# A change to a kernel

A Trainium2 kernel in raw Bass. Each change is traced through the code before it is run; then its result is given, and at the end why.

## The inputs

From the reference program:

~~~python
D_MODEL = 1024
BATCH = 1
SEQ = 256
DEPTH = 2
N_MIXERS = 2
ATT_HEADS = 16
ATT_HEAD_DIM = D_MODEL // ATT_HEADS
MOBA_BLOCK = 256
MOBA_TOPK = 3
MOBA_Q_CHUNK = 64
RET_HEADS = 4
RET_KEY_DIM = D_MODEL // RET_HEADS
RET_VAL_DIM = 2 * RET_KEY_DIM
RET_CHUNK = 128
FFN_DIM = 2816
CONV_WIDTH = 3
LN_EPS = 1e-5
GN_EPS = 1e-5
DEEPNORM_ALPHA = (2.0 * DEPTH) ** 0.25
DEEPNORM_BETA = (8.0 * DEPTH) ** -0.25
N_ATT_LAYERS = (DEPTH + 1) // 2
N_RET_LAYERS = DEPTH // 2
NEG_INF = -1e30
kernel_name = "moba_retnet_interleaved_deepnorm_convffn"
_drawn_inputs = setup_inputs
def setup_inputs(seed: int = 0) -> dict:
    key = jax.random.key(seed)
    ks = jax.random.split(key, 16)
    f32 = jnp.float32
    D, F = D_MODEL, FFN_DIM
    ret_in = 2 * RET_HEADS * RET_KEY_DIM + 2 * RET_HEADS * RET_VAL_DIM
    ret_v = RET_HEADS * RET_VAL_DIM
    def nrm(k, shape, fan_in, scale=1.0):
        return jax.random.normal(k, shape, f32) * (fan_in ** -0.5) * scale
    return {
        "x": jax.random.normal(ks[0], (BATCH, SEQ, D), f32),
        "att_w_in": nrm(ks[1], (N_ATT_LAYERS, D, 3 * D), D),
        "att_w_out": nrm(ks[2], (N_ATT_LAYERS, D, D), D, DEEPNORM_BETA),
        "ret_w_in": nrm(ks[3], (N_RET_LAYERS, D, ret_in), D),
        "ret_w_out": nrm(ks[4], (N_RET_LAYERS, ret_v, D), ret_v, DEEPNORM_BETA),
        "ret_gn_g": 1.0 + 0.02 * jax.random.normal(ks[5], (N_RET_LAYERS, ret_v), f32),
        "ret_gn_b": 0.02 * jax.random.normal(ks[6], (N_RET_LAYERS, ret_v), f32),
        "mix_ln_g": 1.0 + 0.02 * jax.random.normal(ks[7], (DEPTH, D), f32),
        "mix_ln_b": 0.02 * jax.random.normal(ks[8], (DEPTH, D), f32),
        "ffn_ln_g": 1.0 + 0.02 * jax.random.normal(ks[9], (DEPTH, D), f32),
        "ffn_ln_b": 0.02 * jax.random.normal(ks[10], (DEPTH, D), f32),
        "ffn_w_up": nrm(ks[11], (DEPTH, D, 2 * F), D),
        "ffn_conv_w": nrm(ks[12], (DEPTH, CONV_WIDTH, 2 * F), CONV_WIDTH),
        "ffn_conv_b": 0.02 * jax.random.normal(ks[13], (DEPTH, 2 * F), f32),
        "ffn_w_down": nrm(ks[14], (DEPTH, F, D), F, DEEPNORM_BETA),
    }
def setup_inputs(seed=0):
    import zlib
    import numpy as np
    out = dict(_drawn_inputs(seed))
    spreads = {}
    factors = {'ret_gn_g': 8.0, 'ret_gn_b': 8.0, 'ffn_conv_b': 5.871}
    for name, (base, spread) in spreads.items():
        noise = np.random.default_rng([zlib.crc32(name.encode()), seed]).standard_normal(out[name].shape)
        drawn = base * np.exp(spread * noise) if base else spread * noise
        out[name] = __import__('jax').numpy.asarray(drawn.astype(out[name].dtype))
    for name, factor in factors.items():
        out[name] = (out[name] * factor).astype(out[name].dtype)
    return out
~~~

## The kernel

This version passes the check below. Parts that the changes do not touch are left out, as marked.

~~~python
from contextlib import ExitStack
import concourse.bass as bass
from concourse import mybir
F32 = mybir.dt.float32
F32R = mybir.dt.float32r
ALU = mybir.AluOpType
ACT = mybir.ActivationFunctionType
AX_X = mybir.AxisListType.X
P = 128
SEQ = 256
TT = SEQ // P
D = 1024
KD = D // P
HEADS = 16
HD = D // HEADS
QUADS = 4
RH = 4
RK = D // RH
RV = 2 * RK
FFN = 2816
FT = 2 * FFN // P
PAIRS = FFN // 256
UNIT = 2048
RING = 3
HALF = 256
BANK = 512
# ... lines 27 to 30 left out
CAUSAL = P + SEQ
U_ATT = 0
U_ATT_OUT = U_ATT + 3 * QUADS
U_FFN = [U_ATT_OUT + 4, 0]
U_RET = U_FFN[0] + 3 * PAIRS
U_RET_OUT = U_RET + 6 * RH
U_FFN[1] = U_RET_OUT + 8
UNITS = U_FFN[1] + 3 * PAIRS
LAST_UNIT = [U_FFN[0] - 1, U_RET - 1, U_FFN[1] - 1, UNITS - 1]
ACC_ATT, TR_ATT = [[0, 1], [2, 4]], [[5, 6], [7, 3]]
ACC_FFN, TR_FFN = [[0, 1], [2, 3]], [[6, 7], [4, 5]]
ACC_RET, TR_RET = [[1, 6], [4, 5]], [[2, 3], [0, 7]]
TR_IN = [[0, 1], [2, 3]]
def decoder_trunk(nc, x, att_w_in, att_w_out, ret_w_in, ret_w_out, ret_gn_g, ret_gn_b, mix_ln_g,
                  mix_ln_b, ffn_ln_g, ffn_ln_b, ffn_w_up, ffn_conv_w, ffn_conv_b, ffn_w_down, out):
    with ExitStack() as ctx:
        def sb(name, shape, dt=F32):
            return ctx.enter_context(nc.sbuf_tensor(name, shape, dt))
        def sem(name):
            return ctx.enter_context(nc.semaphore(name))
        raw = sb("raw", [P, RING, UNIT])
        whi = sb("whi", [P, RING, UNIT], F32R)
        wlo = sb("wlo", [P, RING, UNIT], F32R)
        xtok = sb("xtok", [P, TT, D])
        xh = sb("xh", [P, KD, SEQ], F32R)
        xl = sb("xl", [P, KD, SEQ], F32R)
        oh = sb("oh", [P, 2 * KD, SEQ], F32R)
        ol = sb("ol", [P, 2 * KD, SEQ], F32R)
        lnp = sb("lnp", [P, 2, 2, D])
        stage = sb("stage", [FT, 8, P])
        gstage = sb("gstage", [2 * KD, 2, P])
        par = sb("par", [P, 8 * FT + 2 * 2 * KD])
        ident = sb("ident", [P, P])
# ... lines 64 to 77 left out
        rstd = sb("rstd", [P, TT])
        qT = sb("qT", [P, 2, SEQ])
        kT = sb("kT", [P, 2, SEQ])
        vt = sb("vt", [P, TT, BANK])
        sc = sb("sc", [P, 2, CAUSAL])
        pt = sb("pt", [P, 2, CAUSAL])
# ... lines 84 to 89 left out
        zf = sb("zf", [P, 2, SEQ])
        zh = sb("zh", [P, 2, 2, SEQ], F32R)
        zl = sb("zl", [P, 2, 2, SEQ], F32R)
        onrm = sb("onrm", [P, TT, RV])
# ... lines 94 to 100 stand in the diff
        hi_done = sem("hi_done")
        lo_done = sem("lo_done")
        used = sem("used")
        stored = sem("stored")
# ... lines 105 to 107 left out
        acc_ready = sem("acc_ready")
# ... lines 109 to 111 left out
        x_ready = sem("x_ready")
        xt_turned = sem("xt_turned")
        xh_ready = sem("xh_ready")
        xl_ready = sem("xl_ready")
# ... lines 116 to 119 left out
        biased = sem("biased")
# ... lines 121 to 125 left out
        pt_ready = sem("pt_ready")
        pv_done = sem("pv_done")
        o_hi = sem("o_hi")
        o_lo = sem("o_lo")
        rq_copied = sem("rq_copied")
        rk_copied = sem("rk_copied")
        rv_copied = [sem(f"rv_copied{m}") for m in range(TT)]
        rs_ready = sem("rs_ready")
        decayed = sem("decayed")
        ro_ready = sem("ro_ready")
# ... lines 136 to 138 left out
        on_ready = sem("on_ready")
        on_turned = sem("on_turned")
        y_ready = sem("y_ready")
        silu_done = sem("silu_done")
        gated = sem("gated")
        ro_hi = sem("ro_hi")
        ro_lo = sem("ro_lo")
        ffn = [{n: sem(f"{n}_{l}") for n in (
            "scaled", "tap1", "taps_done", "gelu_done", "mult_done", "zh_done", "z_ready")}
            for l in range(2)]
        def cols(t, slot):
            return t[:, slot].rearrange("p (k n) -> p k n", k=KD)
        def rows(t, slot):
            return t[:, slot].rearrange("p (k n) -> p k n", k=2)
        def quarter(t, slot):
            return t[:, slot].rearrange("p (k n) -> p k n", k=4)
        def halves(bank):
            return ps[:, bank, :].rearrange("p (j n) -> p j n", j=2)
        def up_bank(part, s):
            return ps[:, 4 + 2 * part + s, 0:SEQ]
        def tap(l, w):
            return (4 * l + w) * FT
# ... lines 161 to 167 stand in the diff
            if not (isinstance(i, int) and c + RING * i < RING):
                sp.wait_ge(lo_done, c + RING * i - RING + 1)
            sp.dma_start(view(raw, s), src).then_inc(loaded[s], 16)
        def split_hi(act, c, i=0):
# ... lines 172 to 178 stand in the diff
        def split_lo(dve, c, i=0):
            if isinstance(i, int) and c + RING * i >= UNITS:
                return
            s = c % RING
            dve.wait_ge(hi_done, c + RING * i + 1)
            nc.vector.tensor_tensor(wlo[:, s], raw[:, s], whi[:, s].bitcast(F32),
                                    ALU.subtract).then_inc(lo_done, 1)
        def products(dst, ah, al, bh, bl, start, stop):
            nc.tensor.matmul(dst, ah, bh, start=start, stop=False)
            nc.tensor.matmul(dst, ah, bl, start=False, stop=False)
            return nc.tensor.matmul(dst, al, bh, start=False, stop=stop)
        def unit_ready(pe, c, i=0):
            pe.wait_ge(lo_done, c + RING * i + 1)
        def feature_tile(dst, c, j, ks=range(KD)):
            h, l = cols(whi, c % RING), cols(wlo, c % RING)
            for k in ks:
                last = products(dst, h[:, k, j * P:(j + 1) * P], l[:, k, j * P:(j + 1) * P],
                                xh[:, k, :], xl[:, k, :], k == 0, k == KD - 1)
            return last
        def out_rows(acc, ah, al, c, m, kk, first, last):
            h, l = rows(whi, c % RING), rows(wlo, c % RING)
            for n in range(2):
                b = slice(n * BANK, (n + 1) * BANK)
                ins = products(ps[:, acc[m][n], :], ah[:, m * P:(m + 1) * P], al[:, m * P:(m + 1) * P],
                               h[:, kk, b], l[:, kk, b], first, last)
            return ins
# ... lines 205 to 207 left out
        def _(sp):
            def in_cols(w, at):
                return w[:, bass.ds(at, 256)].rearrange("(k p) n -> p k n", p=P)
            def in_rows(w, at):
                return w[bass.ds(at, 256), :].rearrange("(k p) n -> p k n", p=P)
# ... lines 213 to 220 stand in the diff
                             ffn_conv_w[l].rearrange("w (f p) -> f w p", p=P)).then_inc(par_loaded, 16)
                sp.dma_start(stage[:, 4 * l + 3, :],
                             ffn_conv_b[l].rearrange("(f p) -> f p", p=P)).then_inc(par_loaded, 16)
            for i, v in enumerate((ret_gn_g, ret_gn_b)):
                sp.dma_start(gstage[:, i, :], v[0].rearrange("(f p) -> f p", p=P)).then_inc(par_loaded, 16)
# ... lines 226 to 232 left out
            def ffn_loads(l):
                u = U_FFN[l]
                load(sp, u, 0, cols, in_cols(ffn_w_up[l], 0))
                load(sp, u + 1, 0, cols, in_cols(ffn_w_up[l], FFN))
                with sp.Fori(1, PAIRS) as i:
                    load(sp, u - 1, i, cols, in_cols(ffn_w_up[l], i * 256))
                    load(sp, u, i, cols, in_cols(ffn_w_up[l], i * 256 + FFN))
# ... lines 240 to 265 stand in the diff
            def step(ins):
                n[0] += 1
                ins.then_inc(const_step, 1)
# ... lines 269 to 318 left out
            def ffn_all(l):
                ffn_pair(ffn[l], 0, 0)
                with pool.Fori(1, PAIRS - 1) as i:
                    ffn_pair(ffn[l], i, 0)
                ffn_pair(ffn[l], PAIRS - 1, 1)
# ... lines 324 to 326 left out
            with pool.Fori(0, RH) as h:
                pool.wait_ge(gvar_ready, h + 1)
                nc.gpsimd.tensor_tensor(rstd[:], veps[:], mhalf[:], ALU.pow).then_inc(grstd_ready, 1)
                pool.wait_ge(ro_hi, h + 1)
                nc.gpsimd.tensor_tensor(ol[:, bass.ds(4 * h, 4), :], ygn[:],
                                        oh[:, bass.ds(4 * h, 4), :].bitcast(F32),
                                        ALU.subtract).then_inc(ro_lo, 1)
            layer_norm(2)
            ffn_all(1)
# ... lines 336 to 343 stand in the diff
                            xh[:, 4 * g:4 * g + 4, m * P:(m + 1) * P],
                            ps[:, tr[m][g], :].rearrange("p (k n) -> p k n", k=4), ACT.Copy
                        ).then_inc(xh_ready, 1)
            def q_copy(t):
                act.wait_ge(used, RING * t + 1)
                if not isinstance(t, int) or t > 0:
                    act.wait_ge(s_ready, 4 * t)
                nc.scalar.activation(qT[:], halves(0), ACT.Copy, scale=HD ** -0.5).then_inc(q_copied, 1)
# ... lines 352 to 354 left out
            def exps(t, h):
                act.wait_ge(max_ready, 4 * t + h + 1)
                for m, (a, b) in enumerate(((0, P), (P, CAUSAL))):
                    last = nc.scalar.activation(sc[:, h % 2, a:b], sc[:, h % 2, a:b], ACT.Exp,
                                                bias=nmax[:, h, m:m + 1], accum_out=rsum[:, h, m:m + 1])
                last.then_inc(exp_ready, 1)
            def pt_copy(t, h):
                act.wait_ge(p_turned, 4 * t + h + 1)
                if h >= 2:
                    act.wait_ge(pv_done, 4 * t + h - 1)
                nc.scalar.activation(pt[:, h % 2, :], ps[:, 5 + h % 2, 0:CAUSAL], ACT.Copy)\
                    .then_inc(pt_ready, 1)
            def out_hi(t, pair):
                act.wait_ge(pv_done, 4 * t + 2 * pair + 2)
                nc.scalar.activation(oh[:, bass.ds(2 * t + pair, 1), :], halves(7)[:, pair:pair + 1, :],
                                     ACT.Copy).then_inc(o_hi, 1)
            def quad(t, core, copies):
                split_hi(act, U_ATT + 2, t)
# ... lines 373 to 393 stand in the diff
            q_copy(0)
            split_hi(act, 4)
            k_copy(0)
            act.wait_ge(par_turned, 1)
            nc.scalar.activation(par[:], ps[:, 7, 0:par.shape[1]], ACT.Copy).then_inc(par_copied, 1)
# ... lines 399 to 427 left out
            def ffn_iter(l, i):
                u = U_FFN[l]
                z_hi(l, i - 1, 0)
                split_hi(act, u + 1, i)
                ffn_conv(l, i, 0, ua)
                split_hi(act, u + 2, i)
                gelu(l, i)
                ffn_conv(l, i, 1, ug)
                split_hi(act, u + 3, i)
            def ffn_all(l):
# ... lines 438 to 442 left out
                with act.Fori(1, PAIRS - 1) as i:
                    ffn_iter(l, i)
                ffn_iter(l, PAIRS - 1)
                z_hi(l, PAIRS - 1, 1)
# ... lines 447 to 485 stand in the diff
                        nc.vector.tensor_tensor(
                            xl[:, ks, ts], ps[:, tr[m][g], :].rearrange("p (k n) -> p k n", k=4),
                            xh[:, ks, ts].bitcast(F32), ALU.subtract).then_inc(xl_ready, 1)
            steps = [0]
            def layer_norm(n, acc):
# ... lines 491 to 496 left out
                for m in range(TT):
# ... lines 498 to 501 left out
                    for c in range(2):
                        half = xtok[:, m, c * BANK:(c + 1) * BANK]
# ... lines 504 to 512 left out
                        .then_inc(var_ready, 1)
                    step(nc.vector.scalar_tensor_tensor(out=xtok[:, m, :], in0=xtok[:, m, :],
                                                        scalar=mv[:, m, 0:1], in1=lnp[:, n % 2, 0, :],
# ... lines 516 to 524 stand in the diff
                if h >= 2:
                    dve.wait_ge(p_turned, g - 1)
                nc.vector.scalar_tensor_tensor(out=sc[:, h % 2, :], in0=dist[:], scalar=slopes[:, bass.ds(g, 1)],
                                               in1=ps[:, score_bank(t, h), 0:CAUSAL], op0=ALU.mult,
                                               op1=ALU.add).then_inc(biased, 1)
                dve.wait_ge(biased, g + 1)
                for m, (a, b) in enumerate(((0, P), (P, CAUSAL))):
                    last = nc.vector.tensor_reduce(nmax[:, h, m:m + 1], sc[:, h % 2, a:b], AX_X, ALU.max,
                                                   negate=True)
                last.then_inc(max_ready, 1)
            def normalise(t, h):
                g = 4 * t + h
                dve.wait_ge(exp_ready, g + 1)
                nc.vector.reciprocal(rinv[:, h, :], rsum[:, h, :]).then_inc(inv_ready, 1)
                dve.wait_ge(inv_ready, g + 1)
                for m, (a, b) in enumerate(((0, P), (P, CAUSAL))):
                    last = nc.vector.tensor_scalar(sc[:, h % 2, a:b], sc[:, h % 2, a:b], rinv[:, h, m:m + 1],
                                                   None, ALU.mult)
                last.then_inc(p_ready, 1)
            def out_lo(t, pair):
                dve.wait_ge(o_hi, 2 * t + pair + 1)
                at = bass.ds(2 * t + pair, 1)
                nc.vector.tensor_tensor(ol[:, at, :], halves(7)[:, pair:pair + 1, :],
                                        oh[:, at, :].bitcast(F32), ALU.subtract).then_inc(o_lo, 1)
            def v_copy(t):
                dve.wait_ge(used, RING * t + 3)
                if not isinstance(t, int) or t > 0:
# ... lines 552 to 565 stand in the diff
                if copies:
# ... lines 567 to 574 stand in the diff
            split_lo(dve, 4)
            v_copy(0)
            dve.wait_ge(const_step, consts["attention"])
# ... lines 578 to 599 left out
            def ffn_iter(l, i):
                u = U_FFN[l]
                split_lo(dve, u + 1, i)
                ffn_taps(l, i, 0, ua)
                split_lo(dve, u + 2, i)
                ffn_taps(l, i, 1, ug)
                split_lo(dve, u + 3, i)
            def ffn_all(l):
# ... lines 608 to 614 left out
                split_lo(dve, U_FFN[l] + 3 * PAIRS + 1)
            ffn_all(0)
            layer_norm(1, ACC_FFN)
# ... lines 618 to 632 stand in the diff
                    nc.vector.bn_stats(st6[:, m, 0, :], ps[:, bank, :]).then_inc(dve_gn, 1)
                st = [st6[:, :, 0, i] for i in range(6)]
                dve.wait_ge(dve_gn, GN_STEPS * h + TT)
                nc.vector.tensor_tensor(gm[:, 0, :], st[1], st[4], ALU.add)
                nc.vector.tensor_tensor(gm[:, 1, :], st[1], st[4], ALU.subtract)
                nc.vector.tensor_tensor(gm[:, 2, :], st[2], st[5], ALU.add).then_inc(dve_gn, 1)
                dve.wait_ge(dve_gn, GN_STEPS * h + TT + 1)
# ... lines 640 to 644 left out
                dve.wait_ge(dve_gn, GN_STEPS * h + TT + 2)
                nc.vector.tensor_tensor(veps[:], gm[:, 3, :], gm[:, 4, :], ALU.add).then_inc(gvar_ready, 1)
                dve.wait_ge(grstd_ready, h + 1)
# ... lines 648 to 657 stand in the diff
            ffn_all(1)
# ... lines 659 to 678 stand in the diff
                ks = range(4 * half, 4 * half + 4)
                if u < 2:
                    last = feature_tile(halves(u)[:, j, :], u, j, ks)
                else:
                    h, l = cols(whi, u), cols(wlo, u)
                    for k in ks:
                        last = products(halves(2)[:, j, :], xh[:, k, j * P:(j + 1) * P],
                                        xl[:, k, j * P:(j + 1) * P], h[:, k, :], l[:, k, :],
                                        k == 0, k == KD - 1)
                if x_ % 4 == 3:
                    last.then_inc(used, 1)
            def head_rows(h):
                return slice(HD * (h % 2), HD * (h % 2) + HD), h // 2
            def score(t, h):
                rs, pair = head_rows(h)
# ... lines 694 to 704 stand in the diff
                                 start=True, stop=True).then_inc(s_ready, 1)
            def turn_p(t, h):
                pe.wait_ge(p_ready, 4 * t + h + 1)
                for b in range(3):
# ... lines 709 to 739 stand in the diff
            for i in range(8):
                nc.tensor.transpose(ps[:, 7, i * FT:(i + 1) * FT], stage[:, i, :], ident[0:FT, 0:FT])
            for i in range(2):
                last = nc.tensor.transpose(ps[:, 7, GN + i * 2 * KD:GN + (i + 1) * 2 * KD], gstage[:, i, :],
                                           ident[0:2 * KD, 0:2 * KD])
            last.then_inc(par_turned, 1)
            pe.wait_ge(par_copied, 1)
            with pe.Fori(1, QUADS) as t:
                for x_ in range(12):
                    core(t - 1, x_)
# ... lines 750 to 858 stand in the diff
def kernel(**inputs):
    import numpy as _np
    import concourse.bacc as _bacc
# ... lines 862 to 876 left out
~~~

## The check

Each version is built for the chip and then run in the instruction-level simulator with its race detector on. The run must end, and the outputs must be finite and agree with the reference within bounds. A version can fail by a data race, a semaphore race, a deadlock, NaN or inf, wrong values, a read of memory that it has not written, or a refusal by the build. The simulator fills memory that was never written with NaN and refuses most reads of bytes that still belong to an earlier tile.

## Change 1, to the kernel above

~~~diff
--- before.py
+++ after.py
@@ -94,7 +94,10 @@
         ygn = sb("ygn", [P, 4, SEQ])
         sg = sb("sg", [P, 4, SEQ])
         ps = ctx.enter_context(nc.psum_tensor("ps", [P, 8, BANK], F32))
-        x_loaded = sem("x_loaded")
+        x_loaded = [sem(f"x_loaded{m}") for m in range(TT)]
+        first_loaded = [sem(f"first_loaded{i}") for i in range(2)]
+        first_hi = sem("first_hi")
+        first_lo = sem("first_lo")
         par_loaded = sem("par_loaded")
         lnp_loaded = [sem(f"lnp_loaded{i}") for i in range(4)]
         loaded = [sem(f"loaded{i}") for i in range(RING)]
@@ -161,7 +164,7 @@
         def up_unit(l, i, part):
             return U_FFN[l] + part if isinstance(i, int) and i == 0 else U_FFN[l] - 1 + part
         def score_bank(t, h):
-            return 3 if isinstance(t, int) and t == QUADS - 1 else 3 + h % 2
+            return (3, 5)[h % 2] if isinstance(t, int) and t == QUADS - 1 else 3 + h % 2
         GN = 8 * FT
         def load(sp, c, i, view, src):
             s = c % RING
@@ -172,7 +175,7 @@
             if isinstance(i, int) and c + RING * i >= UNITS:
                 return
             s = c % RING
-            act.wait_ge(loaded[s], 16 * (c // RING + i + 1))
+            act.wait_ge(loaded[s], 16 * (c // RING + i + (s != 0)))
             if not (isinstance(i, int) and c + RING * i < RING):
                 act.wait_ge(used, c + RING * i - RING + 1)
             nc.scalar.activation(whi[:, s], raw[:, s], ACT.Copy).then_inc(hi_done, 1)
@@ -213,8 +216,13 @@
             def ln_params(slot, n, g, b):
                 for i, v in enumerate((g, b)):
                     sp.dma_start(lnp[:, slot, i, :], v.partition_broadcast(P)).then_inc(lnp_loaded[n], 16)
-            sp.dma_start(xtok[:, :, :], x[0].rearrange("(m p) d -> p m d", p=P)).then_inc(x_loaded, 16)
-            for j in range(3):
+            for m in range(TT):
+                sp.dma_start(xtok[:, m, :], x[0, m * P:(m + 1) * P, :]).then_inc(x_loaded[m], 16)
+            for i in range(2):
+                sp.dma_start(cols(raw, 0)[:, 4 * i:4 * i + 4, :],
+                             att_w_in[0, i * BANK:(i + 1) * BANK, 0:256].rearrange("(k p) n -> p k n", p=P))\
+                  .then_inc(first_loaded[i], 16)
+            for j in range(1, 3):
                 load(sp, j, 0, cols, in_cols(att_w_in[0], j * D))
             for l in range(2):
                 sp.dma_start(stage[:, 4 * l:4 * l + 3, :],
@@ -240,26 +248,28 @@
                     load(sp, u + 1, i, rows, in_rows(ffn_w_down[l], i * 256 - 256))
                 load(sp, u + 3 * PAIRS - 1, 0, rows, in_rows(ffn_w_down[l], FFN - 256))
             ffn_loads(0)
-            sp.wait_ge(x_ready, TT)
+            sp.wait_ge(x_ready, 4)
             ln_params(0, 2, mix_ln_g[1], mix_ln_b[1])
             with sp.Fori(0, RH) as h:
                 for j in range(2):
-                    load(sp, U_RET + j, 2 * h, cols, in_cols(ret_w_in[0], h * RK + j * D))
-                for j in range(2):
-                    load(sp, U_RET + 2 + j, 2 * h, quarter,
+                    load(sp, U_RET + j, 2 * h, quarter,
                          ret_w_in[0][j * BANK:(j + 1) * BANK, bass.ds(h * RV + 2 * D, RV)]
                          .rearrange("(k p) n -> p k n", p=P))
+                for j in range(2):
+                    load(sp, U_RET + 2 + j, 2 * h, cols, in_cols(ret_w_in[0], h * RK + j * D))
                 for j in range(2):
                     load(sp, U_RET + 4 + j, 2 * h, cols, in_cols(ret_w_in[0], h * RV + 4 * D + j * 256))
             for j in range(8):
                 load(sp, U_RET_OUT + j, 0, rows, in_rows(ret_w_out[0], j * 256))
-            sp.wait_ge(x_ready, 2 * TT)
+            sp.wait_ge(x_ready, 8)
             ln_params(1, 3, ffn_ln_g[1], ffn_ln_b[1])
             ffn_loads(1)
             for m in range(TT):
-                sp.wait_ge(x_ready, 3 * TT + m + 1)
-                sp.dma_start(out[0, m * P:(m + 1) * P, :], xtok[:, m, :]).then_inc(stored, 16)
-            sp.wait_ge(stored, 16 * TT)
+                for c in range(2):
+                    sp.wait_ge(x_ready, 12 + 2 * m + c + 1)
+                    b = slice(c * BANK, (c + 1) * BANK)
+                    sp.dma_start(out[0, m * P:(m + 1) * P, b], xtok[:, m, b]).then_inc(stored, 16)
+            sp.wait_ge(stored, 16 * 2 * TT)
         @block.gpsimd
         def _(pool):
             n = [0]
@@ -336,8 +346,8 @@
             layer_norm(3)
         @block.scalar
         def _(act):
-            def turned_hi(n, tr):
-                for m in range(TT):
+            def turned_hi(n, tr, *tiles):
+                for m in tiles or range(TT):
                     for g in range(2):
                         act.wait_ge(xt_turned, 4 * n + 2 * m + g + 1)
                         nc.scalar.activation(
@@ -373,21 +383,27 @@
                 exps(core, 0)
                 exps(core, 1)
                 pt_copy(core, 0)
+                pt_copy(core, 1)
                 split_hi(act, U_ATT + 3, t)
                 exps(core, 2)
-                pt_copy(core, 1)
                 exps(core, 3)
+                out_hi(core, 0)
                 if copies:
                     q_copy(t)
-                pt_copy(core, 2)
-                out_hi(core, 0)
                 split_hi(act, U_ATT + 4, t)
                 if copies:
                     k_copy(t)
+                pt_copy(core, 2)
                 pt_copy(core, 3)
                 out_hi(core, 1)
-            split_hi(act, 0)
-            turned_hi(0, TR_IN)
+            turned_hi(0, TR_IN, 0)
+            for i in range(2):
+                act.wait_ge(first_loaded[i], 16)
+                half = slice(i * UNIT // 2, (i + 1) * UNIT // 2)
+                ins = nc.scalar.activation(whi[:, 0, half], raw[:, 0, half], ACT.Copy)
+                ins.then_inc(hi_done if i else first_hi, 1)
+                if i == 0:
+                    turned_hi(0, TR_IN, 1)
             split_hi(act, 1)
             split_hi(act, 2)
             split_hi(act, 3)
@@ -447,39 +463,51 @@
                 split_hi(act, U_FFN[l] + 3 * PAIRS + 1)
             ffn_all(0)
             turned_hi(2, TR_FFN)
-            with act.Fori(0, RH) as h:
+            def ret_gain(h, banks):
+                act.wait_ge(on_turned, h + 1)
+                act.wait_ge(ro_lo, h + 1)
+                for j in range(4):
+                    nc.scalar.activation(ygn[:, j, :], halves(banks[j // 2])[:, j % 2, :], ACT.Identity,
+                                         bias=par[:, bass.ds(4 * h + (GN + 2 * KD + j), 1)],
+                                         scale=par[:, bass.ds(4 * h + (GN + j), 1)]).then_inc(y_ready, 1)
+            def ret_hi(h):
+                act.wait_ge(gated, h + 1)
+                nc.scalar.activation(oh[:, bass.ds(4 * h, 4), :], ygn[:], ACT.Copy).then_inc(ro_hi, 1)
+            def ret_head(h, before):
                 split_hi(act, U_RET + 2, 2 * h)
                 split_hi(act, U_RET + 3, 2 * h)
-                act.wait_ge(used, U_RET + 6 * h + 1)
+                if before:
+                    ret_gain(h - 1, (4, 5))
+                act.wait_ge(used, U_RET + 6 * h + 2)
+                nc.scalar.activation(vt[:, 0, :], ps[:, 2, :], ACT.Copy).then_inc(rv_copied[0], 1)
+                if before:
+                    ret_hi(h - 1)
+                split_hi(act, U_RET + 4, 2 * h)
+                act.wait_ge(used, U_RET + 6 * h + 3)
                 nc.scalar.activation(qT[:], halves(0), ACT.Copy).then_inc(rq_copied, 1)
-                split_hi(act, U_RET + 4, 2 * h)
-                act.wait_ge(used, U_RET + 6 * h + 2)
-                nc.scalar.activation(kT[:], halves(1), ACT.Copy).then_inc(rk_copied, 1)
                 split_hi(act, U_RET + 5, 2 * h)
                 act.wait_ge(used, U_RET + 6 * h + 4)
-                nc.scalar.activation(vt[:, 0, :], ps[:, 2, :], ACT.Copy).then_inc(rv_copied[0], 1)
+                nc.scalar.activation(kT[:], halves(1), ACT.Copy).then_inc(rk_copied, 1)
                 split_hi(act, U_RET + 6, 2 * h)
                 act.wait_ge(used, U_RET + 6 * h + 5)
                 nc.scalar.activation(sg[:, 0:2, :], halves(4), ACT.Silu).then_inc(silu_done, 1)
                 split_hi(act, U_RET + 7, 2 * h)
                 act.wait_ge(used, U_RET + 6 * h + 6)
                 nc.scalar.activation(sg[:, 2:4, :], halves(5), ACT.Silu).then_inc(silu_done, 1)
-                act.wait_ge(on_turned, h + 1)
-                act.wait_ge(ro_lo, h + 1)
-                for j in range(4):
-                    nc.scalar.activation(ygn[:, j, :], halves(2 + j // 2)[:, j % 2, :], ACT.Identity,
-                                         bias=par[:, bass.ds(4 * h + (GN + 2 * KD + j), 1)],
-                                         scale=par[:, bass.ds(4 * h + (GN + j), 1)]).then_inc(y_ready, 1)
-                act.wait_ge(gated, h + 1)
-                nc.scalar.activation(oh[:, bass.ds(4 * h, 4), :], ygn[:], ACT.Copy).then_inc(ro_hi, 1)
-            for j in range(8):
+            ret_head(0, False)
+            with act.Fori(1, RH) as h:
+                ret_head(h, True)
+            split_hi(act, U_RET_OUT + 2)
+            ret_gain(RH - 1, (2, 3))
+            ret_hi(RH - 1)
+            for j in range(1, 8):
                 split_hi(act, U_RET_OUT + 2 + j)
             turned_hi(3, TR_RET)
             ffn_all(1)
         @block.vector
         def _(dve):
-            def turned_lo(n, tr):
-                for m in range(TT):
+            def turned_lo(n, tr, *tiles):
+                for m in tiles or range(TT):
                     for g in range(2):
                         dve.wait_ge(xh_ready, 4 * n + 2 * m + g + 1)
                         ks, ts = slice(4 * g, 4 * g + 4), slice(m * P, (m + 1) * P)
@@ -516,9 +544,11 @@
                                                         op0=ALU.subtract, op1=ALU.mult))
                     settle()
                     dve.wait_ge(rstd_ready, TT * n + m + 1)
-                    nc.vector.scalar_tensor_tensor(out=xtok[:, m, :], in0=xtok[:, m, :],
-                                                   scalar=rstd[:, m:m + 1], in1=lnp[:, n % 2, 1, :],
-                                                   op0=ALU.mult, op1=ALU.add).then_inc(x_ready, 1)
+                    for c in range(2):
+                        b = slice(c * BANK, (c + 1) * BANK)
+                        nc.vector.scalar_tensor_tensor(out=xtok[:, m, b], in0=xtok[:, m, b],
+                                                       scalar=rstd[:, m:m + 1], in1=lnp[:, n % 2, 1, b],
+                                                       op0=ALU.mult, op1=ALU.add).then_inc(x_ready, 1)
             def scores(t, h):
                 g = 4 * t + h
                 dve.wait_ge(s_ready, g + 1)
@@ -552,14 +582,16 @@
                     dve.wait_ge(pv_done, 4 * t)
                 nc.vector.tensor_copy(vt[:, :, 0:HALF], halves(2)).then_inc(v_copied, 1)
             def quad(t, core, copies):
+                scores(core, 0)
+                scores(core, 1)
+                normalise(core, 0)
+                normalise(core, 1)
                 split_lo(dve, U_ATT + 2, t)
-                for h in range(2):
-                    scores(core, h)
-                    normalise(core, h)
+                scores(core, 2)
+                scores(core, 3)
                 split_lo(dve, U_ATT + 3, t)
-                for h in range(2, 4):
-                    scores(core, h)
-                    normalise(core, h)
+                normalise(core, 2)
+                normalise(core, 3)
                 out_lo(core, 0)
                 split_lo(dve, U_ATT + 4, t)
                 out_lo(core, 1)
@@ -567,8 +599,14 @@
                     v_copy(t)
             nc.vector.memset(st6[:], 0.0).then_inc(o_lo, 1)
             nc.vector.memset(mv[:], 0.0).then_inc(ro_lo, 1)
-            split_lo(dve, 0)
-            turned_lo(0, TR_IN)
+            turned_lo(0, TR_IN, 0)
+            for i in range(2):
+                dve.wait_ge(hi_done if i else first_hi, 1)
+                half = slice(i * UNIT // 2, (i + 1) * UNIT // 2)
+                nc.vector.tensor_tensor(wlo[:, 0, half], raw[:, 0, half], whi[:, 0, half].bitcast(F32),
+                                        ALU.subtract).then_inc(lo_done if i else first_lo, 1)
+                if i == 0:
+                    turned_lo(0, TR_IN, 1)
             split_lo(dve, 1)
             split_lo(dve, 2)
             split_lo(dve, 3)
@@ -618,15 +656,22 @@
             turned_lo(2, TR_FFN)
             GN_STEPS = TT + 2
             dve.wait_ge(const_step, consts["retention"])
-            with dve.Fori(0, RH) as h:
-                for j in range(2, 6):
+            def ret_gate(h):
+                dve.wait_ge(y_ready, 4 * h + 4)
+                dve.wait_ge(silu_done, 2 * h + 2)
+                nc.vector.tensor_tensor(ygn[:], ygn[:], sg[:], ALU.mult).then_inc(gated, 1)
+            def ret_head(h, before):
+                split_lo(dve, U_RET + 2, 2 * h)
+                split_lo(dve, U_RET + 3, 2 * h)
+                if before:
+                    ret_gate(h - 1)
+                dve.wait_ge(used, U_RET + 6 * h + 2)
+                nc.vector.tensor_copy(vt[:, 1, :], ps[:, 3, :]).then_inc(rv_copied[1], 1)
+                for j in range(4, 7):
                     split_lo(dve, U_RET + j, 2 * h)
-                dve.wait_ge(used, U_RET + 6 * h + 4)
-                nc.vector.tensor_copy(vt[:, 1, :], ps[:, 3, :]).then_inc(rv_copied[1], 1)
                 dve.wait_ge(rs_ready, h + 1)
                 nc.vector.tensor_tensor(pt[:, 0:1, :], ps[:, 6:7, 0:CAUSAL], decay[:, bass.ds(h, 1), :],
                                         ALU.mult).then_inc(decayed, 1)
-                split_lo(dve, U_RET + 6, 2 * h)
                 split_lo(dve, U_RET + 7, 2 * h)
                 for m, bank in enumerate((7, 0)):
                     dve.wait_ge(ro_ready, TT * h + m + 1)
@@ -648,10 +693,12 @@
                 for m, bank in enumerate((7, 0)):
                     nc.vector.tensor_scalar(onrm[:, m, :], ps[:, bank, :], gmean[:, m:m + 1], rstd[:, m:m + 1],
                                             ALU.subtract, ALU.mult).then_inc(on_ready, 1)
-                dve.wait_ge(y_ready, 4 * h + 4)
-                dve.wait_ge(silu_done, 2 * h + 2)
-                nc.vector.tensor_tensor(ygn[:], ygn[:], sg[:], ALU.mult).then_inc(gated, 1)
-            for j in range(8):
+            ret_head(0, False)
+            with dve.Fori(1, RH) as h:
+                ret_head(h, True)
+            split_lo(dve, U_RET_OUT + 2)
+            ret_gate(RH - 1)
+            for j in range(1, 8):
                 split_lo(dve, U_RET_OUT + 2 + j)
             layer_norm(2, ACC_RET)
             turned_lo(3, TR_RET)
@@ -659,20 +706,26 @@
             layer_norm(3, ACC_FFN)
         @block.tensor
         def _(pe):
-            def turn_x(n, m, tr):
+            def turn_x(m, tr, n=None):
                 for g in range(2):
+                    if n is not None:
+                        pe.wait_ge(x_ready, 4 * n + 2 * m + g + 1)
                     for k in range(4):
                         last = nc.tensor.transpose(ps[:, tr[m][g], k * P:(k + 1) * P],
                                                    xtok[:, m, (4 * g + k) * P:(4 * g + k + 1) * P], ident[:])
                     last.then_inc(xt_turned, 1)
             def turn_after_ln(n, tr):
                 for m in range(TT):
-                    pe.wait_ge(x_ready, TT * n + m + 1)
-                    turn_x(n, m, tr)
-                pe.wait_ge(xl_ready, 4 * (n + 2))
+                    turn_x(m, tr, n)
+            def x_parts(n, m, g):
+                pe.wait_ge(xl_ready, 4 * (n + 1) + 2 * m + g + 1)
             def project_chunk(t, x_):
                 u, j, half = x_ // 4, x_ // 2 % 2, x_ % 2
-                if x_ % 4 == 0:
+                if isinstance(t, int) and x_ < 2:
+                    x_parts(-1, 1, x_)
+                if isinstance(t, int) and x_ == 0:
+                    pe.wait_ge(first_lo, 1)
+                elif x_ % 4 == 0 or isinstance(t, int) and x_ == 1:
                     unit_ready(pe, U_ATT + u, t)
                     if not isinstance(t, int) or t > 0:
                         pe.wait_ge((q_copied, k_copied, v_copied)[u], t)
@@ -694,11 +747,10 @@
                 if h == 0:
                     pe.wait_ge(q_copied, t + 1)
                     pe.wait_ge(k_copied, t + 1)
-                if isinstance(t, int) and t == QUADS - 1:
-                    if h >= 1:
-                        pe.wait_ge(biased, 4 * t + h)
-                elif h >= 2:
+                if h >= 2:
                     pe.wait_ge(biased, 4 * t + h - 1)
+                if isinstance(t, int) and t == QUADS - 1 and h == 3:
+                    pe.wait_ge(pt_ready, 4 * t + 1)
                 bank = ps[:, score_bank(t, h), :]
                 nc.tensor.matmul(bank[:, 0:P], qT[rs, pair, 0:P], kT[rs, pair, 0:P], start=True, stop=True)
                 nc.tensor.matmul(bank[:, P:CAUSAL], qT[rs, pair, P:SEQ], kT[rs, pair, :],
@@ -709,31 +761,32 @@
                     last = nc.tensor.transpose(ps[:, 5 + h % 2, b * P:(b + 1) * P],
                                                sc[:, h % 2, b * P:(b + 1) * P], ident[:])
                 last.then_inc(p_turned, 1)
-            def values(t, h):
-                rs, pair = head_rows(h)
-                pe.wait_ge(pt_ready, 4 * t + h + 1)
-                if h == 0:
+            def values(t, pair):
+                hs = (2 * pair, 2 * pair + 1)
+                if pair == 0:
                     pe.wait_ge(v_copied, t + 1)
-                    pe.wait_ge(o_lo, 2 * t + 1)
-                if h == 2:
-                    pe.wait_ge(o_lo, 2 * t + 2)
-                dst = halves(7)[rs, pair, :]
-                nc.tensor.matmul(dst, vt[:, 0, h * HD:(h + 1) * HD], pt[:, h % 2, 0:SEQ], start=True, stop=False)
-                nc.tensor.matmul(dst[:, P:SEQ], vt[:, 1, h * HD:(h + 1) * HD], pt[:, h % 2, SEQ:CAUSAL],
-                                 start=False, stop=True).then_inc(pv_done, 1)
+                pe.wait_ge(o_lo, 2 * t + pair + 1)
+                for h in hs:
+                    pe.wait_ge(pt_ready, 4 * t + h + 1)
+                    nc.tensor.matmul(halves(7)[head_rows(h)[0], pair, :], vt[:, 0, h * HD:(h + 1) * HD],
+                                     pt[:, h % 2, 0:SEQ], start=True, stop=False)
+                for h in hs:
+                    nc.tensor.matmul(halves(7)[head_rows(h)[0], pair, P:SEQ], vt[:, 1, h * HD:(h + 1) * HD],
+                                     pt[:, h % 2, SEQ:CAUSAL], start=False, stop=True).then_inc(pv_done, 1)
             def core(t, x_):
-                for h in range(4):
-                    if x_ == 2 * h:
-                        score(t, h)
-                    if x_ == 2 * h + 3:
-                        turn_p(t, h)
-                    if x_ == 2 * h + 5:
-                        values(t, h)
+                for pair in range(2):
+                    if x_ == (0, 5)[pair]:
+                        score(t, 2 * pair)
+                        score(t, 2 * pair + 1)
+                    if x_ == (4, 9)[pair]:
+                        turn_p(t, 2 * pair)
+                        turn_p(t, 2 * pair + 1)
+                    if x_ == (6, 11)[pair]:
+                        values(t, pair)
             pe.wait_ge(const_step, 2)
-            pe.wait_ge(x_loaded, 16)
             for m in range(TT):
-                turn_x(0, m, TR_IN)
-            pe.wait_ge(xl_ready, 4)
+                pe.wait_ge(x_loaded[m], 16)
+                turn_x(m, TR_IN)
             for x_ in range(12):
                 project_chunk(0, x_)
             pe.wait_ge(par_loaded, 16 * 6)
@@ -750,109 +803,153 @@
                     project_chunk(t, x_)
             for name in (q_copied, k_copied, v_copied):
                 pe.wait_ge(name, QUADS)
-            for j in range(4):
-                c = U_ATT_OUT + j
-                for x_ in range(4):
-                    if j < 3:
-                        core(QUADS - 1, 4 * j + x_)
-                    if x_ == 0:
-                        unit_ready(pe, c)
-                        pe.wait_ge(o_lo, 7 if j < 3 else 9)
-                    m, kk = x_ // 2, x_ % 2
-                    k = 2 * j + kk
-                    last = out_rows(ACC_ATT, oh[:, k, :], ol[:, k, :], c, m, kk, k == 0, k == KD - 1)
-                    if j == 3 and x_ == 1:
-                        last.then_inc(acc_ready, 1)
-                last.then_inc(used, 1)
+            def att_out(j, m, kk):
+                k = 2 * j + kk
+                return out_rows(ACC_ATT, oh[:, k, :], ol[:, k, :], U_ATT_OUT + j, m, kk, k == 0, k == KD - 1)
+            order = [(j, m, kk) for j in range(2) for m in range(TT) for kk in range(2)]
+            order += [(j, m, kk) for m in range(TT) for j in range(2, 4) for kk in range(2)]
+            for x_, (j, m, kk) in enumerate(order):
+                if x_ < 12:
+                    core(QUADS - 1, x_)
+                if (m, kk) == (0, 0):
+                    unit_ready(pe, U_ATT_OUT + j)
+                    pe.wait_ge(o_lo, 1 + 2 * (QUADS - 1) if j < 3 else 1 + 2 * QUADS)
+                last = att_out(j, m, kk)
+                if (j, m, kk) == (3, 0, 1):
+                    last.then_inc(acc_ready, 1)
+                if (m, kk) == (1, 1):
+                    last.then_inc(used, 1)
             turn_after_ln(0, TR_ATT)
-            def up_pair(l, i, part):
+            def up_pair(l, i, part, after_ln=None):
                 c = up_unit(l, i, part)
+                if after_ln is not None:
+                    x_parts(after_ln, 1, 0)
                 unit_ready(pe, c, i)
                 if not isinstance(i, int) or i > 0:
                     pe.wait_ge(ffn[l]["taps_done"], 2 * i + part - 1)
-                feature_tile(up_bank(part, 0), c, 0)
+                feature_tile(up_bank(part, 0), c, 0, range(4))
+                if after_ln is not None:
+                    x_parts(after_ln, 1, 1)
+                feature_tile(up_bank(part, 0), c, 0, range(4, 8))
                 feature_tile(up_bank(part, 1), c, 1).then_inc(used, 1)
-            def down_pair(l, c, i, pair, z=0, first=False, last=False):
+            def down(l, c, m, kk, z=0, first=False, last=False):
+                return out_rows(ACC_FFN, zh[:, z, kk, :], zl[:, z, kk, :], c, m, kk,
+                                first and kk == 0, last and kk == 1)
+            def down_pair(l, i, first=False):
+                c = U_FFN[l] + 1
                 unit_ready(pe, c, i)
-                pe.wait_ge(ffn[l]["z_ready"], pair + 1)
+                pe.wait_ge(ffn[l]["z_ready"], i)
                 for m in range(TT):
                     for kk in range(2):
-                        ins = out_rows(ACC_FFN, zh[:, z, kk, :], zl[:, z, kk, :], c, m, kk,
-                                       first and kk == 0, last and kk == 1)
-                    if last and m == 0:
-                        ins.then_inc(acc_ready, 1)
+                        ins = down(l, c, m, kk, first=first)
                 ins.then_inc(used, 1)
-            def ffn_iter(l, i, first=False):
-                up_pair(l, i, 0)
-                up_pair(l, i, 1)
-                down_pair(l, U_FFN[l] + 1, i, i - 1, first=first)
-            def ffn_all(l):
-                up_pair(l, 0, 0)
+            def ffn_all(l, after_ln):
+                up_pair(l, 0, 0, after_ln)
                 up_pair(l, 0, 1)
-                ffn_iter(l, 1, first=True)
+                up_pair(l, 1, 0)
+                up_pair(l, 1, 1)
+                down_pair(l, 1, first=True)
                 with pe.Fori(2, PAIRS - 1) as i:
-                    ffn_iter(l, i)
-                ffn_iter(l, PAIRS - 1)
-                down_pair(l, U_FFN[l] + 3 * PAIRS - 1, 0, PAIRS - 1, z=1, last=True)
-            ffn_all(0)
-            turn_after_ln(1, TR_FFN)
-            with pe.Fori(0, RH) as h:
-                for j in range(2):
-                    unit_ready(pe, U_RET + j, 2 * h)
-                    feature_tile(halves(j)[:, 0, :], U_RET + j, 0)
-                    feature_tile(halves(j)[:, 1, :], U_RET + j, 1).then_inc(used, 1)
+                    up_pair(l, i, 0)
+                    up_pair(l, i, 1)
+                    down_pair(l, i)
+                up_pair(l, PAIRS - 1, 0)
+                up_pair(l, PAIRS - 1, 1)
+                cs = [U_FFN[l] + 3 * PAIRS - 2, U_FFN[l] + 3 * PAIRS - 1]
+                unit_ready(pe, cs[0])
+                pe.wait_ge(ffn[l]["z_ready"], PAIRS - 1)
+                down(l, cs[0], 0, 0)
+                down(l, cs[0], 0, 1)
+                down(l, cs[0], 1, 0)
+                unit_ready(pe, cs[1])
+                pe.wait_ge(ffn[l]["z_ready"], PAIRS)
+                down(l, cs[1], 0, 0, z=1)
+                down(l, cs[1], 0, 1, z=1, last=True).then_inc(acc_ready, 1)
+                down(l, cs[0], 1, 1).then_inc(used, 1)
+                down(l, cs[1], 1, 0, z=1)
+                down(l, cs[1], 1, 1, z=1, last=True).then_inc(used, 1)
+            ffn_all(0, 0)
+            def ret_v(h, j, after_ln=None):
+                c = U_RET + j
+                unit_ready(pe, c, 2 * h)
+                wh, wl = quarter(whi, c % RING), quarter(wlo, c % RING)
+                for m in range(TT):
+                    if after_ln is not None:
+                        if m == 1:
+                            turn_x(1, TR_FFN, after_ln)
+                        x_parts(after_ln, m, 0)
+                    for kk in range(4):
+                        k = 4 * j + kk
+                        last = products(ps[:, 2 + m, :], xh[:, k, m * P:(m + 1) * P],
+                                        xl[:, k, m * P:(m + 1) * P], wh[:, kk, :], wl[:, kk, :],
+                                        k == 0, k == KD - 1)
+                last.then_inc(used, 1)
+            def ret_turn(h, banks):
+                for m in range(TT):
+                    pe.wait_ge(on_ready, TT * h + m + 1)
+                    for j in range(4):
+                        last = nc.tensor.transpose(halves(banks[j // 2])[:, j % 2, m * P:(m + 1) * P],
+                                                   onrm[:, m, j * P:(j + 1) * P], ident[:])
+                last.then_inc(on_turned, 1)
+            def ret_head(h):
+                for j in range(2, 4):
+                    c = U_RET + j
+                    unit_ready(pe, c, 2 * h)
+                    feature_tile(halves(j - 2)[:, 0, :], c, 0)
+                    feature_tile(halves(j - 2)[:, 1, :], c, 1).then_inc(used, 1)
+                c = U_RET + 4
+                unit_ready(pe, c, 2 * h)
+                feature_tile(halves(4)[:, 0, :], c, 0)
                 pe.wait_ge(rq_copied, h + 1)
-                for j in range(2):
-                    c = U_RET + 2 + j
-                    unit_ready(pe, c, 2 * h)
-                    wh, wl = quarter(whi, c % RING), quarter(wlo, c % RING)
-                    for m in range(TT):
-                        for kk in range(4):
-                            k = 4 * j + kk
-                            last = products(ps[:, 2 + m, :], xh[:, k, m * P:(m + 1) * P],
-                                            xl[:, k, m * P:(m + 1) * P], wh[:, kk, :], wl[:, kk, :],
-                                            k == 0, k == KD - 1)
-                    last.then_inc(used, 1)
                 pe.wait_ge(rk_copied, h + 1)
                 for m, (a, b) in enumerate(((0, SEQ), (SEQ, CAUSAL))):
                     for k in range(2):
                         last = nc.tensor.matmul(ps[:, 6, a:b], kT[:, k, m * P:(m + 1) * P],
                                                 qT[:, k, m * P:SEQ], start=k == 0, stop=k == 1)
                 last.then_inc(rs_ready, 1)
-                for j in range(2):
-                    c = U_RET + 4 + j
-                    unit_ready(pe, c, 2 * h)
-                    feature_tile(halves(4 + j)[:, 0, :], c, 0)
-                    feature_tile(halves(4 + j)[:, 1, :], c, 1).then_inc(used, 1)
-                    if j == 0:
-                        pe.wait_ge(decayed, h + 1)
-                        pe.wait_ge(rv_copied[0], h + 1)
-                        pe.wait_ge(rv_copied[1], h + 1)
-                        nc.tensor.matmul(ps[:, 7, :], pt[:, 0, 0:P], vt[:, 0, :], start=True, stop=True)\
-                            .then_inc(ro_ready, 1)
-                        nc.tensor.matmul(ps[:, 0, :], pt[:, 0, P:SEQ], vt[:, 0, :], start=True, stop=False)
-                        nc.tensor.matmul(ps[:, 0, :], pt[:, 0, SEQ:CAUSAL], vt[:, 1, :], start=False, stop=True)\
-                            .then_inc(ro_ready, 1)
-                for m in range(TT):
-                    pe.wait_ge(on_ready, TT * h + m + 1)
-                    for j in range(4):
-                        last = nc.tensor.transpose(halves(2 + j // 2)[:, j % 2, m * P:(m + 1) * P],
-                                                   onrm[:, m, j * P:(j + 1) * P], ident[:])
-                last.then_inc(on_turned, 1)
+                feature_tile(halves(4)[:, 1, :], c, 1).then_inc(used, 1)
+                unit_ready(pe, c + 1, 2 * h)
+                feature_tile(halves(5)[:, 0, :], c + 1, 0)
+                pe.wait_ge(decayed, h + 1)
+                pe.wait_ge(rv_copied[0], h + 1)
+                pe.wait_ge(rv_copied[1], h + 1)
+                nc.tensor.matmul(ps[:, 7, :], pt[:, 0, 0:P], vt[:, 0, :], start=True, stop=True)\
+                    .then_inc(ro_ready, 1)
+                nc.tensor.matmul(ps[:, 0, :], pt[:, 0, P:SEQ], vt[:, 0, :], start=True, stop=False)
+                nc.tensor.matmul(ps[:, 0, :], pt[:, 0, SEQ:CAUSAL], vt[:, 1, :], start=False, stop=True)\
+                    .then_inc(ro_ready, 1)
+                feature_tile(halves(5)[:, 1, :], c + 1, 1).then_inc(used, 1)
+            turn_x(0, TR_FFN, 1)
+            ret_v(0, 0, after_ln=1)
+            x_parts(1, 1, 1)
+            ret_v(0, 1)
+            ret_head(0)
+            with pe.Fori(1, RH) as h:
+                ret_v(h, 0)
+                pe.wait_ge(silu_done, 2 * h)
+                ret_turn(h - 1, (4, 5))
+                ret_v(h, 1)
+                ret_head(h)
             pe.wait_ge(silu_done, 2 * RH)
-            for j in range(8):
-                c = U_RET_OUT + j
-                unit_ready(pe, c)
-                pe.wait_ge(ro_lo, j // 2 + 2)
-                for m in range(TT):
-                    for kk in range(2):
-                        k = 2 * j + kk
-                        last = out_rows(ACC_RET, oh[:, k, :], ol[:, k, :], c, m, kk, k == 0, k == 2 * KD - 1)
-                    if j == 7 and m == 0:
-                        last.then_inc(acc_ready, 1)
-                last.then_inc(used, 1)
+            def ret_out(j, m, kk):
+                k = 2 * j + kk
+                return out_rows(ACC_RET, oh[:, k, :], ol[:, k, :], U_RET_OUT + j, m, kk, k == 0,
+                                k == 2 * KD - 1)
+            order = [(j, m, kk) for j in range(6) for m in range(TT) for kk in range(2)]
+            order += [(j, m, kk) for m in range(TT) for j in range(6, 8) for kk in range(2)]
+            for j, m, kk in order:
+                if (m, kk) == (0, 0):
+                    if j == 1:
+                        ret_turn(RH - 1, (2, 3))
+                    unit_ready(pe, U_RET_OUT + j)
+                    pe.wait_ge(ro_lo, j // 2 + 2)
+                last = ret_out(j, m, kk)
+                if (j, m, kk) == (7, 0, 1):
+                    last.then_inc(acc_ready, 1)
+                if (m, kk) == (1, 1):
+                    last.then_inc(used, 1)
             turn_after_ln(2, TR_RET)
-            ffn_all(1)
+            ffn_all(1, 2)
 _INS = ["x", "att_w_in", "att_w_out", "ret_w_in", "ret_w_out", "ret_gn_g", "ret_gn_b", "mix_ln_g",
         "mix_ln_b", "ffn_ln_g", "ffn_ln_b", "ffn_w_up", "ffn_conv_w", "ffn_conv_b", "ffn_w_down"]
 _OUTS = [((1, SEQ, D), "float32")]
~~~

### Trace

1. The diff, hunk by hunk.
- Semaphores: `x_loaded` becomes a list, and `first_loaded`, `first_hi`, `first_lo` are new.
- `score_bank`: the last quad uses banks 3 and 5.
- `split_hi`: the count on `loaded[0]` drops by one unit.
- SP: x loads per tile, unit 0 in two halves, retention units reordered (v before q and k), `x_ready` counts doubled, four output stores.
- ACT: `turned_hi` takes tiles, `quad` reordered, unit 0 split in halves, retention peeled with the gain of head h-1 inside head h.
- DVE: the same for `turned_lo`, `quad`, unit 0 and retention. Layer norm writes each tile in two halves, with two `x_ready` increments.
- PE: `turn_x`, `x_parts`, `project_chunk`, `score`, `values` by pairs, `core` with new steps, a new `order` list for the attention output, and new FFN tail, retention and retention output.

2. Unit 0. Unit 0 no longer increments `loaded[0]`, so unit 3 brings it to 16. `split_hi(act, 3)` waits for 16*(1+0+0)=16, which matches. Slots 1 and 2 keep 16*(c//RING+i+1). The first half holds k 0..3, which is columns 0..1023 under `cols`. Chunk x_=0 reads k 0..3 after `first_lo`; x_=1 reads k 4..7 after `lo_done` 1. Every byte read has a writer before it.

3. The input transposes. `x_parts(-1, 1, 0)` waits for `xl_ready` 3, and x_=1 waits for 4. DVE gives 1 and 2 for tile 0, then the first half of wlo, then 3 and 4. Banks 0 and 1 of TR_IN are drained by count 2, before the projection writes bank 0. `tiles or range(TT)` with `(0,)` takes tile 0, since a one-entry tuple is true. This start-up holds.

4. Can the paired `core` stall in a steady quad? Take PE t=1, core 0.
- x_=0 scores heads 0 and 1 in banks 3 and 4. DVE runs `scores` 0, 1, then `normalise` 0, 1, while ACT supplies `exps` 0, 1 after splitting unit 5 (needs `used` 3, present).
- x_=4 turns both heads on `p_ready` 1 and 2, and ACT copies both into pt.
- x_=5 scores heads 2 and 3 on `biased` 1 and 2.
- x_=6 runs `values(0, 0)`, needing `o_lo` 1, which is the memset's increment.
- ACT's split of unit 6 needs `used` 4, reached at x_=3, and unit 7 needs 5, reached at x_=7.
- x_=9 turns heads 2 and 3. x_=11 runs `values(0, 1)` with `o_lo` 2, given by `out_lo(0, 0)`.

No instruction here waits on something later in its own chain.

5. Is pt overwritten early? `pt_copy` of head 2 waits for `pv_done` 4t+1, and that count rises only at head 0's second matmul. The two heads of a pair write bank 7 in partitions 0-63 and 64-127. The Trainium skill's PSUM page clears written-bits per bank and quadrant, so the second head's `start=True` leaves the first head's sum alone. The accumulation survives.

6. Bank 5 in the last quad. Head 1's score lands in bank 5. `turn_p(3, 0)` overwrites it after `p_ready` 13, which DVE gives in `normalise(3, 0)`, behind `scores(3, 1)`. The PSUM page has VectorE's queue strictly FIFO, so that read is over. Head 3's score waits for `pt_ready` 13 as well as `biased` 14. Both reuses are closed by those waits.

7. The attention output `order`, run by hand. The first list gives 8 entries, j=0 and 1: indices 0 to 7. The second list has m outermost: index 8 is (2,0,0), 9 is (2,0,1), 10 is (3,0,0), 11 is (3,0,1), 12 is (2,1,0), 13 is (2,1,1), 14 is (3,1,0), 15 is (3,1,1). `if x_ < 12: core(QUADS - 1, x_)` precedes each entry's own waits.

Index 8 needs `o_lo` 1+2*3=7. The memset gives 1 and quads 0 to 2 give six more, so 7 arrives.

Index 10 has j=3, so its wait is `1 + 2 * QUADS`, which is 9. Which instruction brings `o_lo` to 9?

8. The count of `o_lo`. The printed increments are the memset (1) and `out_lo(t, pair)`, eight in all, so 9 is the total and needs `out_lo(3, 1)`. That waits for `o_hi` 2*3+1+1=8, from `out_hi(3, 1)`. That waits for `pv_done` 4*3+2+2=16. Counts 15 and 16 come from `values(3, 1)`, which `core` issues at `x_ == (6, 11)[pair]`, so at index 11.

PE stands at index 10, and the wait is ahead of index 11 in the same instruction stream. At index 10 `pv_done` can be at most 14 and `o_lo` at most 8. Does `core(3, 10)` do any of it? The lists are (0, 5), (4, 9) and (6, 11), so 10 matches nothing.

The old loop ran all twelve core steps in j<3 and met `o_lo` 9 only at j=3, so the wait used to come after the values. Moving (3,0,0) to index 10 puts it one step ahead of its producer. The wait cannot be met.

9. Who else stops? DVE stays in the last quad's `out_lo(core, 1)`, ACT in `out_hi(core, 1)`. Nothing in either can free PE. The engine order does not depend on timing, so this happens on every run.

10. Later parts, briefly. `x_ready` totals 4 per norm, and SP's 4, 8 and 12+2m+c+1 agree. In the retention gain, banks 4 and 5 are guarded by `silu_done` 2h before `ret_turn(h - 1, (4, 5))`. The FFN tail waits for `z_ready` PAIRS-1 and then PAIRS, in order. None of this is reached.

11. Forecast. The start-up and steady quads hold. In the last quad PE waits at index 10 for `o_lo` 9, whose chain begins with `values(3, 1)` at index 11 of PE's own stream. The cycle PE → DVE → ACT → PE is certain on every schedule, and no race was found ahead of it. The run should hang in the attention output projection.

Verdict before the run: it deadlocks (chance of passing: 2 in 100).

### Result

The version deadlocked.

~~~text
DeadlockException: Deadlock detected!
simulate(): machine quiescent with 22 timeline(s) still parked — deadlock:
  core 0 I-1363: parked on SemWait { wait: SyncWait { sync_type: semaphore, id: 141, ant_name: Some("o_hi"), wait_mode: sem_ge_imm, wait_value: Some(8), wait_reg: None }, receive_overhead_ns: 7 }
  core 0 I-2461: parked on SemWait { wait: SyncWait { sync_type: semaphore, id: 142, ant_name: Some("o_lo"), wait_mode: sem_ge_imm, wait_value: Some(9), wait_reg: None }, receive_overhead_ns: 29 }
  core 0 I-394: parked on SemWait { wait: SyncWait { sync_type: semaphore, id: 123, ant_name: Some("var_ready"), wait_mode: sem_ge_imm, wait_value: Some(1), wait_reg: None }, receive_overhead_ns: 35 }
[cut]
~~~

## Trying a fix

Step 8 found it: PE's wait for `o_lo` 9 at index 10 precedes `values(3, 1)` at index 11, leaving `out_lo` on `o_hi` 8; the list is cut. `(3, 0, 0)` must move to index 11, keeping tile 0 first; the retention `order` has no `core` steps.

~~~diff
--- before.py
+++ after.py
@@ -808,5 +808,5 @@
                 return out_rows(ACC_ATT, oh[:, k, :], ol[:, k, :], U_ATT_OUT + j, m, kk, k == 0, k == KD - 1)
             order = [(j, m, kk) for j in range(2) for m in range(TT) for kk in range(2)]
-            order += [(j, m, kk) for m in range(TT) for j in range(2, 4) for kk in range(2)]
+            order += [(2, 0, 0), (2, 0, 1), (2, 1, 0), (3, 0, 0), (3, 0, 1), (2, 1, 1), (3, 1, 0), (3, 1, 1)]
             for x_, (j, m, kk) in enumerate(order):
                 if x_ < 12:
~~~

`core(QUADS - 1, 11)` now precedes the wait for `o_lo` 9 at index 11. Its own needs, `pt_ready` 16 and `o_lo` 8, come from steps up to 9. Each bank still receives k in rising order, and `used` still rises for j=2 before j=3. Unit 15 stays in its ring slot throughout. The retention and FFN tails never ran, so a hidden race or count there is the main risk; their printed waits agree. Chance of passing: 85 in 100.

The patched version passed the check.

The run confirms that (3, 0, 0) at index 11 clears the deadlock and that the later parts pass in the simulator; the patched version was not run on a chip. The patch cures the fault. It gives up one place: tile 0's `acc_ready` moves from entry 11 to 12. "must move to index 11" is too strong: by the code, issuing `values(3, 1)` before index 10's wait also breaks the cycle (not run).

## Why change 1 failed

An engine's instruction stream cannot pass a wait that only its own later instruction can bring about, even through other engines. The rule comes from in-order waiting in PE's stream. Before the change, the guard `if j < 3` placed all twelve `core` steps in the first three units, ahead of the larger `o_lo` count at j=3. A chip would hang as well.

The trace in hindsight. The forecast was right. Steps 7 and 8 decided it, and their indices and counts hold. Step 4's close, that no instruction waits on something later, partly rested on `k_copy`, whose body is left out; the run reaching the last quad settles that doubt, and the start-up of steps 2 and 3, for the simulator. The retention and FFN parts of step 10 were not reached in this run; the patched version contains the same lines there and passed. The trace named no second fault.

To carry over. When the order of one engine's work changes, write out the new order and check that no wait stands ahead of a step on the same engine that the chain meeting the wait needs.
